# A change to a kernel

A Trainium2 kernel in raw Bass. Each change is traced through the code before it is run; then its result is given, and at the end why.

## The inputs

From the reference program:

~~~python
D_MODEL = 1024
BATCH = 1
SEQ = 256
DEPTH = 2
HEAD_DIM = 64
BLOCK = 128
A_HEADS = 8
A_KV_HEADS = 2
WINDOW = 128
B_HEADS = 8
FOX_BIAS_INIT = 3.0
C_HEADS = 8
IDX_HEADS = 4
IDX_DIM = 64
DSA_TOPK_MAX = 256
D_HEADS = 8
MLA_Q_RANK = 256
MLA_KV_RANK = 128
MLA_NOPE = 64
MLA_ROPE = 32
MLA_V = 64
ROPE_THETA = 10000.0
N_EXPERTS = 16
N_GROUPS = 4
EXPERTS_PER_GROUP = N_EXPERTS // N_GROUPS
TOPK_GROUPS = 1
TOPK_EXPERTS = 2
D_FF_EXPERT = 512
LN_EPS = 1e-5
RMS_EPS = 1e-6
ALPHA = (2 * DEPTH) ** 0.25
BETA = (8 * DEPTH) ** -0.25
N_EVEN = (DEPTH + 1) // 2
N_ODD = DEPTH // 2
MIX_WIDTH = A_HEADS * HEAD_DIM + B_HEADS * HEAD_DIM
EVEN_SIZES = (A_HEADS * HEAD_DIM, A_KV_HEADS * HEAD_DIM, A_KV_HEADS * HEAD_DIM,
              B_HEADS * HEAD_DIM, B_HEADS * HEAD_DIM, B_HEADS * HEAD_DIM, B_HEADS)
EVEN_VALUE_SLOTS = (2, 5)
ODD_VALUE_SLOTS = (2,)
N_SUB = 3
HALF_STEP = 0.5
D_FF = 2816
CONV_WIDTH = 4
EPS = 1e-6
LRU_WIDTH = D_MODEL
LRU_HEADS = 8
LRU_C = 8.0
def setup_inputs(seed=0):
    out = dict(first_inputs(seed))
    for name, value in second_inputs(seed + 1).items():
        if name != "x":
            out[name + "_2"] = value
    return out
def setup_inputs(seed=0):
    import zlib
    import numpy as np
    out = dict(_drawn_inputs(seed))
    spreads = {}
    factors = {'even_b_f': 40.008,
     'even_sinks': 2.713,
     'odd_q_norm': 8.0,
     'odd_kv_norm': 8.0,
     'lru_ba_2': 8.0,
     'lru_bx_2': 8.0,
     'ssd_conv_b_2': 3.327,
     'ssd_d_2': 3.231,
     'mlstm_conv_b_2': 2.97,
     'mlstm_norm_g_2': 2.886,
     'mlstm_skip_2': 4.309}
    for name, (base, spread) in spreads.items():
        noise = np.random.default_rng([zlib.crc32(name.encode()), seed]).standard_normal(out[name].shape)
        drawn = base * np.exp(spread * noise) if base else spread * noise
        out[name] = jnp.asarray(drawn.astype(out[name].dtype))
    for name, factor in factors.items():
        out[name] = (out[name] * factor).astype(out[name].dtype)
    return out
~~~

## The kernel

This version passes the check below. Parts that the changes do not touch are left out, as marked.

~~~python
from contextlib import ExitStack
import numpy as np
import concourse.bass as bass
from concourse import mybir
ALU = mybir.AluOpType
ACT = mybir.ActivationFunctionType
F32 = mybir.dt.float32
F32R = mybir.dt.float32r
AX = mybir.AxisListType
P = 128
T = 256
TT = T // P
D = 1024
KD = D // P
# ... lines 15 to 21 left out
NE, DFE = 16, 512
# ... lines 23 to 33 left out
N_PIECE = 6 * NE
MOD_SLOTS = (2, 5)
X_PARTS = [(0, 1), (1, 1), (2, 2), (4, 2), (6, 2)]
X_OF = [0, 1, 2, 2, 3, 3, 4, 4]
XS = len(X_PARTS)
# ... lines 39 to 42 left out
N_UNIT = 2 * DENSE + NE - DENSE
# ... lines 44 to 59 left out
PC = 256
EVEN_SPANS = [(0, 256), (256, 1024), (1024, 1792), (1792, 2304)]
HYB_SPANS = [(1024, 1792), (1792, 2560), (4096, 4624), (2560, 3328), (3328, 4096), (0, 768), (768, 1024)]
C_ID, C_NEGW, C_NEGC, C_CAUS, C_TRIT, C_BD, C_COS, C_SIN, C_TIE, C_QSC, NCONST = np.cumsum(
# ... lines 64 to 68 left out
        self.name, self.kind, self.n, self.u, self.cb, self.ub, self.v2, self.me = name, kind, n, u, cb, ub, v2, me
# ... lines 70 to 72 left out
        self.pieces, self.used, self.n_proj, self.before = [], [], 0, None
        self.quarter, self.frees, self.after_tile = [], [], {}
class Head:
    def __init__(self, kind, h, scale, at, q, k, v):
        self.kind, self.h, self.scale, self.at, self.q, self.k, self.v = kind, h, scale, at, q, k, v
# ... lines 78 to 86 left out
    for kind, first in GROUPS[name]:
# ... lines 88 to 140 left out
def make_plan(a):
    items, plan = [], []
    def project(r, w, spans=None, pc=PC):
        src = w.rearrange("(k p) n -> p k n", p=P)
        for lo, hi in spans or [(lo, min(lo + PW, w.shape[1])) for lo in range(0, w.shape[1], PW)]:
# ... lines 146 to 148 left out
        r.n_proj = len(r.pieces)
    def by_tile(r):
        whole = [p for p in range(r.n_proj) if r.pieces[p][3] == P]
        r.quarter = [whole.index(p) % 4 if p in whole else None for p in range(r.n_proj)]
        r.frees = [whole[whole.index(p) - 4] if p in whole and whole.index(p) >= 4 else None for p in range(r.n_proj)]
        for p in range(4, r.n_proj):
            q = p + 1 if r.quarter[p] is None else p
            r.after_tile.setdefault(r.frees[q], []).append(p)
        r.frees += [whole[-3], whole[-1]]
    def output(r, w):
        src = w.rearrange("(k p) n -> p k n", p=P)
        for k in range(0, w.shape[0] // P, 4):
            r.pieces += [(len(items), D, k2, D, 2) for k2 in (0, 2)]
            items.append([(a0 * D, (a1 - a0, D), src[:, k + a0:k + a1, :]) for a0, a1 in ((0, 2), (2, 3), (3, 4))])
    u = chunks = units = v2 = moes = steps = splits = norms = used = pieces = 0
    for name in STAGES:
        r = Stage(name=name, kind=name.rstrip("01"), n=len(items), u=u, cb=chunks, ub=units, v2=v2, me=moes)
        r.wb, r.pb, r.sb = used, pieces, splits
# ... lines 167 to 177 stand in the diff
            splits += XS
            u, moes = u + 1, moes + 1
        elif r.kind == "ffn":
            r.layer, r.i, r.sub = int(name[3]), int(name[4]), 2 * int(name[4])
            r.items, r.hs = FFN_G, steps
            items.extend([None] * FFN_G)
            splits += XS
            u, chunks, v2, steps = u + 1, chunks + CH * FFN_G, v2 + 1, steps + 2 * CH * FFN_G
        elif name == "hyb":
# ... lines 187 to 190 left out
            u, v2, splits = u + 1, v2 + 1, splits + XS + KD
        elif name == "mlstm":
# ... lines 193 to 196 left out
            u, v2, splits = u + 1, v2 + 1, splits + XS + KD
# ... lines 198 to 208 left out
        if r.kind in ("even", "moe", "odd"):
# ... lines 210 to 212 left out
    for r, after in zip(work, work[1:]):
        after.before = r
    for r, after in zip(plan, plan[1:]):
        r.scaled_by_pool = r.kind in ("even", "moe", "odd") and after.kind in ("even", "moe", "odd")
    return items, plan, v2
def program(nc, a, out):
    items, plan, v2_end = make_plan(a)
    with ExitStack() as ctx:
        sems = {}
        def S(name):
            if name not in sems:
                sems[name] = ctx.enter_context(nc.semaphore(name))
            return sems[name]
        def sb(name, shape, dt=F32):
# ... lines 227 to 229 left out
        XN = sb("XN", [P, TT, D])
        XT = sb("XT", [P, KD, T])
        ROWB = sb("ROWB", [P, 2, D])
        CON = sb("CON", [P, NCONST])
# ... lines 234 to 249 left out
        WGH, WGL = (sb(n, [P, 2, 2 * KD * P], F32R) for n in ("WGH", "WGL"))
# ... lines 251 to 253 left out
        with nc.sbuf_tensor("AR", [P, NAR], F32) as AR:
            pass
        WDH, WDL = (sb(n, [P, 2, D], F32R) for n in ("WDH", "WDL"))
# ... lines 257 to 259 left out
        FA = sb("FA", [P, 3 * AW])
# ... lines 261 to 309 left out
        SCR = carve(A1 + 5120 + MW, MW)
# ... lines 311 to 416 left out
        AFTER = {r.name: after for r, after in zip(work, work[1:])}
        HYB_TILES = [k for lo, hi in HYB_SPANS for k in range(lo // P, -(-hi // P))]
        TILE_OF = {r.name: [(p, j) for p in range(r.n_proj) for j in range(-(-r.pieces[p][3] // P))]
                   for r in plan if r.name in ("hyb", "mlstm")}
        DT_AT = HYB_TILES.index(36)
        EV_BASE = {"hyb": 0, "mlstm": 37 if any(r.name == "hyb" for r in plan) else 0}
# ... lines 423 to 425 left out
        RG_XD = XN
        LANDS, GU_LANDS, in_slot, gu_slot = [], [], [0] * SLOTS, [0] * SLOTS
        for n, it in enumerate(items):
# ... lines 429 to 431 left out
            LANDS.append(in_slot[n % SLOTS])
            GU_LANDS.append(gu_slot[n % SLOTS])
# ... lines 434 to 440 stand in the diff
            if k == KD:
# ... lines 442 to 448 stand in the diff
            else:
                half, at = r.quarter[p] // 2, r.quarter[p] % 2 * KD * P
                flats = [W[:, half, at:at + KD * P] for W in (WGH, WGL)]
            hi, lo = (W[:, 0:k * w].rearrange("p (k w) -> p k w", k=k) for W in flats)
            return raw, hi, lo
# ... lines 454 to 458 left out
        def down_buffers(r, j):
            b = j % 2
            if exists(r, j, 2):
                return WDH[:, b, :], WDL[:, b, :], HTH[:, b, 0:T], HTL[:, b, 0:T]
            return W3H[:, b * D:(b + 1) * D], W3L[:, b * D:(b + 1) * D], HTH[:, b, T:2 * T], HTL[:, b, T:2 * T]
        def expert_piece(r, p):
            s = p % 6
            raw = ring[:, (r.n + s // 3) % SLOTS, (s % 3) * PIECE:(s % 3 + 1) * PIECE]
            hi, lo = ((WGH[:, 0, :], WGL[:, 0, :]), (WGH[:, 1, :], WGL[:, 1, :]),
# ... lines 468 to 495 left out
        def _(sp):
# ... lines 497 to 500 left out
            def freed(n):
# ... lines 502 to 508 left out
                else:
                    sp.wait_ge(S("piece_lo"), q.pb + sum(1 for x in q.pieces if x[0] <= n))
            for t in range(TT):
                sp.dma_start(X[:, t, :], a["x"][0][t * P:(t + 1) * P, :]).then_inc(S("x_load"), 16)
            def experts(r):
# ... lines 514 to 517 left out
                for p, (i, what, h) in enumerate(MOE_PIECES):
# ... lines 519 to 532 left out
                    raw, _, _ = expert_piece(r, p)
# ... lines 534 to 559 left out
            for t in range(TT):
                sp.wait_ge(S("final"), t + 1)
                sp.dma_start(out[0][t * P:(t + 1) * P, :], XN[:, t, :]).then_inc(S("stored"), 16)
# ... lines 563 to 565 left out
        def _(pool):
# ... lines 567 to 586 left out
            pool.wait_ge(S("piece_hi"), 3)
# ... lines 588 to 624 left out
            for n, r in enumerate(plan):
# ... lines 626 to 631 left out
                if r.name == "odd":
                    if r.n:
                        pool.wait_ge(S("w_used"), r.wb)
                    ld(WUQ, a["odd_w_uq"][0].rearrange("(k p) n -> p k n", p=P), "late_load")
                    ld(WUKV, a["odd_w_ukv"][0], "late_load")
                if r.name == "hyb":
                    if r.n:
                        pool.wait_ge(S("w_used"), r.wb)
# ... lines 640 to 651 left out
                if r.scaled_by_pool:
# ... lines 653 to 656 left out
                    else:
                        pool.wait_ge(S("x_low"), plan[n + 1].sb + XS)
# ... lines 659 to 665 left out
                if r.name == "hyb":
                    pool.wait_ge(S("hyb_made"), 3)
                    for q in range(4):
                        pool.wait_ge(S("tile_out"), EV_BASE["hyb"] + HYB_TILES.index(2 * q + 1) + 1)
# ... lines 670 to 675 left out
                if r.name == "mlstm":
                    pool.wait_ge(S("w_used"), r.wb)
# ... lines 678 to 698 left out
        def _(pe):
# ... lines 700 to 707 left out
            def trn(u, src, between=0):
                if u == 0:
                    pe.wait_ge(S("con_load"), 16)
                for t in range(TT):
                    if t:
                        stream(1, between, XTH[:, 0, 0:P], XTH[:, 0, :])
                    pe.wait_ge(S(f"xn{t}"), u + 1)
                    for j in range(4):
                        for i in range(2):
                            ins = nc.tensor.transpose(PS[:, 4 + j, i * T + t * P:i * T + (t + 1) * P],
                                                      src[:, t, (2 * j + i) * P:(2 * j + i + 1) * P], ID)
                        if t == TT - 1:
                            ins.then_inc(S("xt_ps"), 1)
            def stream(bank, n, w, x):
                for _ in range(n):
                    mm(PS[:, bank, 0:T], w, x, start=True, stop=True)
            def turned_in(r, src):
                stream(4, {"moe": 74 if r.kind == "ffn" else 24, "ffn": 6}.get(r.before.kind, 25),
                       XTH[:, 0, 0:P], XTH[:, 0, :])
                trn(r.u, src, 0 if r.before.kind == "moe" else 3)
                if r.kind == "ffn":
                    gate_row(r, 1)
                    pe.wait_ge(S("hi_gu"), r.cb + 1)
                    stream(3, 8, WGH[:, 0, 0:P], WGH[:, 0, 0:T])
                    return
                pe.wait_ge(S("piece_hi"), r.pb + 1)
                _, hi, _ = piece(r, 0)
                stream(1, 16 if r.kind == "odd" else 10, hi[:, 0, 0:P],
                       hi[:, 0, 0:T] if r.kind == "odd" else hi[:, 0:2, 0:P])
            def keep_warm(bank, n):
                for _ in range(n):
                    nc.tensor.transpose(PS[:, bank, 0:P], ID, ID)
# ... lines 740 to 748 stand in the diff
                halves = last and r.kind in ("hyb", "mlstm")
                parts = [(k, t, (0, 1)) for k, t in (sorted(by_k, key=lambda x: x[1]) if last else by_k)]
                if halves:
                    parts = parts[:2] + [(k, 1, (h,)) for h in range(2) for k in range(2)]
                for n, (k, t, hs) in enumerate(parts):
                    if last and n == 2:
# ... lines 755 to 760 stand in the diff
                                     w_[:, k, 512 * h:512 * h + 512], start=p == r.n_proj and k == 0 and q == 0,
                                     stop=last and k == 1 and q == 2, skip_group_check=True)
                ins.then_inc(S("w_used"), 1)
            def project(r, evac):
                for p in range(r.n_proj):
                    w, i, c0 = r.pieces[p][3], p // 3, PC * (p % 3)
                    if r.kind == "even" and p == 6:
                        forget_gates(r)
                    if r.kind == "even" and p == 8:
# ... lines 770 to 775 stand in the diff
                    _, hi, lo = piece(r, p)
                    by_tile = [(k, t) for t in range(TT) for k in range(KD)]
                    for k, t in sorted(by_tile) if p == 0 else by_tile:
                        if p == 0 and t == 0:
                            pe.wait_ge(S("x_low"), r.sb + X_OF[k] + 1)
                        for q, (x_, w_) in enumerate(((XTH, hi), (XTH, lo), (XTL, hi))):
                            ins = mm(PS[:, 4 * (i % 2) + 2 * t + c0 // 512, c0 % 512:c0 % 512 + w],
                                     x_[:, k, t * P:(t + 1) * P], w_[:, k, :],
                                     start=k == 0 and q == 0, stop=k == KD - 1 and q == 2)
                    ins.then_inc(S("w_used"), 1)
            def first_tiles(r):
                tiles = []
                for f in range(2):
                    p, j = TILE_OF[r.name][f]
                    pe.wait_ge(S("piece_lo"), r.pb + p + 1)
                    tiles.append(tuple(w[:, :, j * P:j * P + P] for w in piece(r, p)[1:]))
                for k in range(KD):
                    pe.wait_ge(S("x_low"), r.sb + X_OF[k] + 1)
                    for f, (hi, lo) in enumerate(tiles):
# ... lines 795 to 797 left out
                        if k == KD - 1:
                            ins.then_inc(S("w_used"), 1)
            def project_tile(r, f, banks):
                p, j = TILE_OF[r.name][f]
                w = min(P, r.pieces[p][3] - j * P)
                if j == 0:
                    pe.wait_ge(S("piece_lo"), r.pb + p + 1)
                if f >= banks:
                    pe.wait_ge(S("tile_out"), EV_BASE[r.name] + f - banks + 1)
                _, hi, lo = piece(r, p)
# ... lines 808 to 811 left out
                ins.then_inc(S("w_used"), 1)
# ... lines 813 to 878 left out
            def forget_gates(r):
                pe.wait_ge(S("small_load"), 16 * N_SMALL)
                pe.wait_ge(S("tm_even"), 1)
                for k in range(KD):
                    ins = mm(PS[0:8, 3, 0:T], WF[:, k, :], XT[:, k, :], start=k == 0, stop=k == KD - 1)
# ... lines 884 to 900 stand in the diff
                pe.wait_ge(S("tm_odd"), 2)
                for h in range(5):
                    for t in range(TT):
# ... lines 904 to 906 left out
                def dots(h):
                    for t, (c0, c1) in enumerate(BLK):
                        ins = mm(PS[:, 4 + h, c0:c1], QIT[0:HD, h, t * P:(t + 1) * P], QIT[0:HD, 4, 0:c1 - c0],
# ... lines 910 to 924 left out
                for t in range(TT):
                    for c0, c1 in ((0, 512), (512, 768)):
                        for k in range(2):
                            ins = mm(PS[:, 2 * t + c0 // 512, 0:c1 - c0], CQT[:, k, t * P:(t + 1) * P],
                                     WUQ[:, k, c0:c1], start=k == 0, stop=k == 1)
# ... lines 930 to 935 left out
                ins.then_inc(S("odd_ps"), 1)
                pe.wait_ge(S("dqkv"), 1)
# ... lines 938 to 946 stand in the diff
                    pe.wait_ge(S("lo_gu"), r.cb + j + 1)
                    if j >= 2:
# ... lines 949 to 951 left out
                    for k, m in sorted(by_half) if j == 0 else by_half:
                        if j == 0 and m == 0:
                            pe.wait_ge(S("x_low"), r.sb + X_OF[k] + 1)
                            if k == 0:
                                pe.wait_ge(S("xt"), 8 * r.u + 2)
                        w = slice((m * KD + k) * P, (m * KD + k + 1) * P)
                        for q, (w_, x_) in enumerate(((WGH, XTH), (WGH, XTL), (WGL, XTH))):
# ... lines 959 to 975 left out
                def down(j):
                    ready(j)
                    rows(j, 0, (0, 1, 2))
                    rows(j, 1, (0, 1, 2)).then_inc(S("w_used"), 1)
                def last_downs(j):
# ... lines 981 to 989 left out
                    rows(j - 2, 1, (1, 2), (1,)).then_inc(S("w_used"), 1)
                    for i in (j - 1, j, j + 1):
                        rows(i, 1, (0, 1, 2), (1,)).then_inc(S("w_used"), 1)
# ... lines 993 to 1031 left out
            def moe(r):
                base, units, picks = N_PIECE * r.me, N_UNIT * r.me, (NE - DENSE) * r.me
# ... lines 1034 to 1067 left out
                def up_all(i, halves=(0, 1)):
                    for h in halves:
                        w = weights(i, "up", h)
                        for t in range(TT):
                            if i == 0 and t == 0:
                                pe.wait_ge(S("x_low"), r.sb + X_OF[4 * h + 3] + 1)
                            if i > 1 and h == 0:
                                pe.wait_ge(S("m_h"), units + unit(i - 1, t) + 1)
# ... lines 1076 to 1081 left out
                def gate_all(i, h):
                    w = weights(i, "gate", h)
                    if h == 0:
                        if i:
                            pe.wait_ge(S("m_htl"), units + unit(i - 1, 1) + 1)
# ... lines 1087 to 1099 left out
                def gate_picked(i):
                    for h in range(2):
                        w = weights(i, "gate", h)
                        if h == 0 and i <= PACK:
                            pe.wait_ge(S("m_htl"), units + unit(i - 1, 1 if i == DENSE else 0) + 1)
                        if h == 0 and i > PACK:
                            pe.wait_ge(S("m_h"), units + unit(i - 1) + 1)
                        ins = expand(4, i, 0, h, w) if i < PACK else expand_packed(4, i, h, w)
                        ins.then_inc(S("m_used"), 1)
                def turned(i, t=0):
                    u = unit(i, t)
                    pe.wait_ge(S("m_h"), units + u + 1)
# ... lines 1112 to 1114 left out
                def down_all(i, halves=(0, 1)):
                    if i == 0:
                        pe.wait_ge(S("m_route"), 5 * r.me + 2)
                    for h in halves:
                        w = weights(i, "down", h)
                        for t in range(TT):
                            u = unit(i, t)
                            pe.wait_ge(S("m_htl"), units + u + 1)
# ... lines 1123 to 1131 left out
                def down_picked(i, h):
                    u = unit(i)
                    if h == 0:
                        pe.wait_ge(S("m_htl"), units + u + 1)
# ... lines 1136 to 1148 left out
                def down_last():
                    u = unit(NE - 1)
                    pe.wait_ge(S("m_htl"), units + u + 1)
# ... lines 1152 to 1161 left out
                def scattered_last():
# ... lines 1163 to 1172 left out
                    ins.then_inc(S("w_used"), 1)
                def gathered(i):
                    pe.wait_ge(S("m_pick"), picks + pair(i)[-1] - DENSE + 1)
                    if i == DENSE:
                        pe.wait_ge(S("x_ready"), r.ln)
                        pe.wait_ge(S("m_h"), units + unit(i - 1, 1) + 1)
# ... lines 1179 to 1186 left out
                def marks(i):
                    if i < DENSE:
                        pe.wait_ge(S("m_htl"), units + unit(i, 1) + 1)
                    elif i < PACK:
                        pe.wait_ge(S("m_h"), units + unit(i) + 1)
# ... lines 1192 to 1214 left out
                def slot(i):
                    if i == 2:
                        pe.wait_ge(S("m_htl"), units + unit(i - 1) + 1)
# ... lines 1218 to 1233 left out
                for k in range(KD):
                    pe.wait_ge(S("xt"), 8 * r.u + k + 1)
# ... lines 1236 to 1287 left out
            def hyb(r):
# ... lines 1289 to 1306 left out
                pe.wait_ge(S("tile_out"), EV_BASE["hyb"] + 37)
# ... lines 1308 to 1370 left out
            def mlstm(r):
# ... lines 1372 to 1378 left out
                for f in range(2, 32):
# ... lines 1380 to 1383 left out
                    if 4 <= f < 20:
                        pe.wait_ge(S("tile_out"), EV_BASE["mlstm"] + f - 3)
# ... lines 1386 to 1391 left out
                pe.wait_ge(S("tile_out"), EV_BASE["mlstm"] + 32)
# ... lines 1393 to 1430 left out
                def values(h):
                    pe.wait_ge(S("pm"), h + 1)
                    pe.wait_ge(S("v2"), 2 * (h + 1))
                    for t in range(TT):
                        for s in range(t + 1):
                            c0 = s * T if t == s else P
                            ins = mm(PS[:, 4, MW + t:MW + t + 1], PM[:, c0:c0 + P], ONES[:, 0:1],
                                     start=s == 0, stop=s == t)
                    for t in range(TT):
                        for s in range(t + 1):
                            c0 = s * T if t == s else P
# ... lines 1442 to 1494 left out
        def _(act):
# ... lines 1496 to 1511 left out
            def summed(t, cols, dst):
                count["xres"] += 1
                act.wait_ge(S("xres"), count["xres"])
                f(XN[:, t, cols], X[:, t, cols], ACT.Square, scale=D ** -0.5, accum_out=dst).then_inc(S("ssq"), 1)
# ... lines 1516 to 1533 left out
            def trn_out(r, u, mod=False, norm=False):
                for k in range(KD):
                    act.wait_ge(S("xt_ps"), 4 * u + k // 2 + 1)
                    src = PS[:, 4 + k // 2, (k % 2) * T:(k % 2 + 1) * T]
                    if mod:
                        i = r.layer * 3 + r.sub
                        f(XT[:, k, :], src, ACT.Identity, scale=MODA[:, i, k:k + 1],
                          bias=MOD[:, r.layer, r.sub * 24 + k:r.sub * 24 + k + 1]).then_inc(S("xt"), 1)
                    elif norm and r is not plan[0]:
                        n = {"moe0": 0, "odd": 1, "moe1": 2}[r.name] * KD + k
                        f(XT[:, k, :], src, ACT.Identity, scale=col("ln_g", n), bias=col("ln_b", n))\
                            .then_inc(S("xt"), 1)
                    else:
                        f(XT[:, k, :], src, ACT.Copy).then_inc(S("xt"), 1)
            def squares(r):
                root_of_squares(r.before.kind != "moe")
            def high(r, p):
                if p >= len(r.pieces):
                    return
                n = r.pieces[p][0]
                act.wait_ge(S(f"w_land{n % SLOTS}"), LANDS[n])
                if r.quarter and p < r.n_proj + 2:
                    if r.frees[p] is not None:
                        act.wait_ge(S("w_used"), r.used[r.frees[p]])
                    elif r.quarter[p] is not None:
                        act.wait_ge(S("gate_up"), r.cb - 1 + r.quarter[p] // 2)
                elif p >= 2:
                    act.wait_ge(S("w_used"), r.used[p - 2])
                elif r.before and r.before.kind == "moe":
                    act.wait_ge(S("m_used"), N_PIECE * (r.before.me + 1) - 2)
                elif r.cb:
# ... lines 1565 to 1579 stand in the diff
            def attention(r, units):
                n = len(units)
                first = {i: g for g, (_, i) in enumerate(GROUPS[r.name])}
                def copies(g):
                    kind, i = GROUPS[r.name][g]
                    w, b = units[i], g % 2
# ... lines 1586 to 1594 left out
                    elif kind == "fox":
                        if i >= 12:
                            act.wait_ge(S("scores"), r.ub + i - 2)
                        for m in range(2):
                            rows = slice(HD * m, HD * m + HD)
                            f(units[i + m].q[0:HD, :], q_[rows, :], ACT.Copy, scale=w.scale).then_inc(S("qk"), 1)
                            f(units[i + m].k[0:HD, :], k_[rows, :], ACT.Copy).then_inc(S("qk"), 1)
# ... lines 1602 to 1633 left out
            def even(r):
# ... lines 1635 to 1637 left out
                for i in range(3):
                    for p in range(3 * i, 3 * i + 3 if i < 2 else 8):
                        high(r, p + 2)
                    act.wait_ge(S("w_used"), r.used[3 * i + 2])
# ... lines 1642 to 1655 left out
            def odd(r):
                trn_out(r, r.u, norm=True)
                for i, w in enumerate((PW, ODD_IN - PW)):
                    for p in range(3 * i, 3 * i + 3 - i):
                        high(r, p + 2)
                    act.wait_ge(S("w_used"), r.used[3 * i + 2])
# ... lines 1662 to 1706 left out
            def expert_high(r, p):
# ... lines 1708 to 1713 left out
                elif p >= 2:
                    act.wait_ge(S("w_used"), r.wb)
                elif r.before:
                    act.wait_ge(S("w_used"), r.before.used[p - 2])
                raw, hi, _ = expert_piece(r, p)
                f(hi, raw, ACT.Copy).then_inc(S("m_hi"), 1)
            def split_high(r, j, gate_up):
                s, b = (r.n + j // CH) % SLOTS, j % 2
                gu, dn = raw_slot(r, j)
                if gate_up:
                    act.wait_ge(S(f"f_land{s}"), GU_LANDS[r.n + j // CH])
                    if j >= 2:
                        act.wait_ge(S("gate_up"), r.cb + j - 1)
                    elif r.before and r.before.kind == "moe":
                        act.wait_ge(S("m_used"), N_PIECE * (r.before.me + 1) - 2)
# ... lines 1729 to 1735 stand in the diff
                    if j >= 2 and exists(r, j, 2):
                        act.wait_ge(S("w_used"), r.wb + j - 1)
                    f(down_buffers(r, j)[0], dn, ACT.Copy).then_inc(S("hi_dn"), 1)
            def hidden_start(r):
                split_high(r, 1, True)
                gate_row_out(r, 1)
                if r.wb:
                    act.wait_ge(S("w_used"), r.wb)
                split_high(r, 0, False)
            def hidden_layer(r):
                modulated = r.name in MOD_TURNS
                after = AFTER[r.name] if r.name in AFTER else None
                for j in range(CH * r.items):
# ... lines 1749 to 1769 left out
            def moe(r):
                base, units, picks = N_PIECE * r.me, N_UNIT * r.me, (NE - DENSE) * r.me
# ... lines 1772 to 1778 left out
                def silu(i, t=0):
                    u = unit(i, t)
                    act.wait_ge(S("m_used"), base + PIECE_AT[i, "gate", 1] + 1)
                    if u >= 2:
                        act.wait_ge(S("m_h"), units + u - 1)
                    f(SGM[:, u % 2, :], PS[:, 4 + t, :], ACT.Silu).then_inc(S("m_unit"), 1)
                def hidden_high(i, t=0):
                    u = unit(i, t)
                    act.wait_ge(S("m_tr"), units + u + 1)
                    f(HTH[:, u % 2, :], PS[:, 4 + t, :], ACT.Copy).then_inc(S("m_unit"), 1)
                def picked_high(i):
                    x0 = (i % 2) * P
                    act.wait_ge(S("m_xg"), picks + pair(i)[-1] - DENSE + 1)
                    if i >= PACK:
                        src, hi, _ = packed_pair(i)
                        f(hi, src, ACT.Copy).then_inc(S("m_xgh"), 2)
# ... lines 1795 to 1817 left out
                def packed_silu(i):
                    act.wait_ge(S("m_tr"), units + unit(i) + 1)
                    f(SGT, PS[:, 4, T:2 * T], ACT.Silu).then_inc(S("m_unit"), 1)
                def packed_high(i):
                    act.wait_ge(S("m_h"), units + unit(i) + 1)
# ... lines 1823 to 1829 left out
                act.wait_ge(S("w_used"), r.wb)
# ... lines 1831 to 1838 left out
                act.wait_ge(S("x_low"), r.sb + XS)
# ... lines 1840 to 1884 left out
                for i in range(PACK, NE):
# ... lines 1886 to 1892 left out
                    after(i, "gate", 1)
                    after(i - 1, "down", 0)
                    sums_high(i - 1)
# ... lines 1896 to 1906 stand in the diff
                trn_out(r, r.u, True)
                hidden_start(r)
                hidden_layer(r)
            def mod(r):
                pass
            def tap(r, f_, raw, banks, dst, w, b, n, i):
                act.wait_ge(S("w_used"), r.wb + f_ + 1)
# ... lines 1914 to 1916 left out
            def tile_out(r, f_, dst, banks):
                act.wait_ge(S("w_used"), r.wb + f_ + 1)
                f(dst, PS[:, f_ % banks, 0:T], ACT.Copy).then_inc(S("tile_out"), 1)
            def hyb(r):
# ... lines 1921 to 1925 left out
                for f_, k in enumerate(HYB_TILES):
# ... lines 1927 to 1943 left out
                    elif k == 36:
                        act.wait_ge(S("w_used"), r.wb + f_ + 1)
# ... lines 1946 to 2008 left out
            def mlstm(r):
# ... lines 2010 to 2030 left out
                for h in range(4):
# ... lines 2032 to 2047 left out
                    for t, (c0, c1) in enumerate(((0, T), (T, MW))):
                        f(EM[:, c0:c1], PS[:, 4, c0:c1], ACT.Exp, bias=GTOK[:, 0, t, h:h + 1]).then_inc(S("em_exp"), 1)
# ... lines 2050 to 2063 left out
        def _(dve):
# ... lines 2065 to 2101 left out
            def low(r, p):
                if p >= len(r.pieces):
                    return
                dve.wait_ge(S("piece_hi"), r.pb + p + 1)
                raw, hi, lo = piece(r, p)
                tt(lo, raw, hi.bitcast(F32), ALU.subtract).then_inc(S("piece_lo"), 1)
            def first_low(r, m):
                if r.kind == "moe":
                    expert_low(r, m)
                elif r.items:
                    split_low(r, m, True)
                else:
                    low(r, m)
            def expert_low(r, p):
# ... lines 2116 to 2118 left out
                raw, hi, lo = expert_piece(r, p)
                tt(lo, raw, hi.bitcast(F32), ALU.subtract).then_inc(S("m_lo"), 1)
            def split_tiles(n, k0, src, m=2):
                V.tensor_copy(XTH[:, k0:k0 + m, :], src).then_inc(S("x_high"), 1)
                dve.wait_ge(S("x_high"), n + 1)
                tt(XTL[:, k0:k0 + m, :], src, XTH[:, k0:k0 + m, :].bitcast(F32), ALU.subtract).then_inc(S("x_low"), 1)
            def residual_norm(r):
# ... lines 2126 to 2137 left out
                for t in range(TT):
                    if t == 0:
                        dve.wait_ge(S("y0"), work.index(r) + 1)
                    else:
                        dve.wait_ge(S("w_used"), r.we)
# ... lines 2143 to 2166 left out
            def begin(r):
                for t in range(TT):
                    inverse(RSTD[:, t:t + 1], SD[:, t:t + 1], r.name, f"begin{t}")
                    ts(XN[:, t, :], X[:, t, :], RSTD[:, t:t + 1]).then_inc(S(f"xn{t}"), 1)
# ... lines 2171 to 2173 left out
            def residual(r):
                dve.wait_ge(S("row"), r.v2 + 1)
                for t, cols in ((0, slice(0, D)), (1, slice(0, 512)), (1, slice(512, D))):
# ... lines 2177 to 2180 left out
                    else:
                        dve.wait_ge(S("w_used"), r.we)
                    c(tt(XN[:, t, cols], PSY[:, t, cols], ROWB[:, 0, cols]))
                    tt(X[:, t, cols], X[:, t, cols], XN[:, t, cols], ALU.add).then_inc(S("xres"), 1)
# ... lines 2185 to 2225 left out
            def even(r):
# ... lines 2227 to 2242 left out
                for p in range(5, 8):
                    low(r, p)
                dve.wait_ge(S("w_used"), r.forget_used)
# ... lines 2246 to 2252 stand in the diff
                ts(CT[0:8, :], NCT[0:8, :], -1.0).then_inc(S("ct"), 1)
                V.tensor_copy(KF[HD:HD + 8, :, :], bc(NCT[0:8, :].unsqueeze(1), (8, 4, T))).then_inc(S("fox_rows"), 1)
                columns()
# ... lines 2256 to 2266 left out
            def rope(dst1, dst2, x1, x2, cos, sin, s4):
                for s_, (x_, y_) in zip(s4, ((x1, cos), (x2, sin), (x1, sin), (x2, cos))):
                    c(tt(s_, x_, y_))
# ... lines 2270 to 2276 stand in the diff
                for p in range(r.n_proj - 1):
                    low(r, p + 2)
                dve.wait_ge(S("tm_odd"), 2)
                for m, (c0, c1) in enumerate(((964, 1220), (1220, 1348))):
                    for t in range(TT):
                        V.tensor_tensor_reduce(((SELM, SCR), (TMPS, TMPS[:, P:]))[m][t][:, 0:c1 - c0], TMO[:, t, c0:c1], TMO[:, t, c0:c1], 1.0 / (c1 - c0), 0.0,
# ... lines 2283 to 2290 left out
                for h in range(4):
                    dve.wait_ge(S("odd_relu"), h + 1)
                    z = (LG, PB)[h // 2][:, h % 2, :]
                    for t, (c0, c1) in enumerate(BLK):
                        before = CON[:, C_CAUS + c0:C_CAUS + c1] if h == 0 else SCR[:, c0:c1]
# ... lines 2296 to 2387 left out
            def split_low(r, j, gate_up):
                b = j % 2
                gu, dn = raw_slot(r, j)
                if gate_up:
                    dve.wait_ge(S("hi_gu"), r.cb + j + 1)
                    high = WGH[:, b, :].bitcast(F32).rearrange("p (k f) -> p k f", f=P)
                    tt(WGL[:, b, :].rearrange("p (k f) -> p k f", f=P), gu, high, ALU.subtract).then_inc(S("lo_gu"), 1)
                else:
                    dve.wait_ge(S("hi_dn"), r.cb + j + 1)
                    high, low_, _, _ = down_buffers(r, j)
                    tt(low_, dn, high.bitcast(F32), ALU.subtract).then_inc(S("lo_dn"), 1)
# ... lines 2399 to 2413 left out
            def hidden_layer(r):
                turn = MOD_TURNS.get(r.name)
                def hidden(j):
# ... lines 2417 to 2423 left out
                    if j >= 2 and exists(r, j, 2):
                        dve.wait_ge(S("w_used"), r.wb + j - 1)
                    _, _, hh, hl = down_buffers(r, j)
# ... lines 2427 to 2448 left out
                        split_low(r, j + 1, False)
                    if q is not None:
                        mod_product(q + 1)
# ... lines 2452 to 2459 stand in the diff
                base, units, picks = N_PIECE * r.me, N_UNIT * r.me, (NE - DENSE) * r.me
                sums = (NE - DENSE + 1) * r.me
                turn = MOD_TURNS[r.name]
                def after(i, what, h):
                    expert_low(r, PIECE_AT[i, what, h] + 4)
                def hidden(i, t=0):
# ... lines 2466 to 2468 left out
                    elif i < DENSE:
# ... lines 2470 to 2475 left out
                    if u >= 2:
                        dve.wait_ge(S("m_tr"), units + u - 1)
# ... lines 2478 to 2484 left out
                def picked_low(i):
                    x0 = (i % 2) * P
                    dve.wait_ge(S("m_xgh"), picks + pair(i)[-1] - DENSE + 1)
                    if i >= PACK:
                        src, hi, lo = packed_pair(i)
                        tt(lo, src, hi.bitcast(F32), ALU.subtract).then_inc(S("m_xgl"), 2)
# ... lines 2491 to 2589 left out
                for i in range(PACK, NE):
# ... lines 2591 to 2596 left out
                    marks(i)
                    after(i - 1, "down", 0)
                    sums_low(i - 1)
# ... lines 2600 to 2605 stand in the diff
                residual_norm(r)
            def ffn(r):
                begin(r)
                split_x(r)
                first_low(r, 1)
# ... lines 2611 to 2630 left out
            def hyb(r):
# ... lines 2632 to 2641 left out
                for f_, k in enumerate(HYB_TILES):
                    for p in r.after_tile.get(f_, []) if f_ != DT_AT + 1 else []:
                        low(r, p)
                    if 8 <= k < 16:
                        dve.wait_ge(S("tile_out"), EV_BASE["hyb"] + f_ + 1)
                        conv4(XL[:, k - 8, :], RAW[:, k % 2, :], "lru_conv_w_2", "lru_conv_b_2", 8, k - 8, "conv")
                    if 24 <= k < 36:
                        dve.wait_ge(S("tile_out"), EV_BASE["hyb"] + f_ + 1)
# ... lines 2650 to 2658 left out
                    if f_ == DT_AT:
# ... lines 2660 to 2667 left out
                        dve.wait_ge(S("tile_out"), EV_BASE["hyb"] + DT_AT + 1)
# ... lines 2669 to 2740 left out
                def normed(g):
                    inverse(H2_RS[:, g, :], H2_RS[:, g, :], "hyb", g)
                    for k in range(4 * g, 4 * g + 4):
                        c(stt(ZH[:, k, :], ZH[:, k, :], col("ssd_norm_g_2", k), H2_RS[:, g, :], ALU.mult, ALU.mult))
                        if k % 2 == 1:
                            dve.wait_ge(S("w_used"), r.used[r.n_proj + k // 2])
                            split_tiles(r.sb + XS + KD // 2 + k // 2, k - 1, ZH[:, k - 1:k + 1, :])
                normed(0)
                mean_square(1)
                low(r, r.n_proj + 5)
# ... lines 2751 to 2756 stand in the diff
                c(V.memset(XM[:, :, 0:3], 0.0))
                split_x(r)
                low(r, 2)
                low(r, 3)
                for k in range(16):
                    low(r, k + 4)
                    dve.wait_ge(S("tile_out"), EV_BASE["mlstm"] + k + 1)
# ... lines 2764 to 2796 left out
                def out_split(q):
                    low(r, r.n_proj + q + 2)
                    dve.wait_ge(S("w_used"), r.used[r.n_proj + q])
                    split_tiles(r.sb + XS + KD // 2 + q, 2 * q, ZM[:, KD + 2 * q:KD + 2 * q + 2, :])
                probs(0)
                for h in range(4):
# ... lines 2803 to 2835 left out
                    if h == 2:
                        for k in range(0, KD, 2):
                            split_tiles(r.sb + XS + k // 2, k, ZM[:, k:k + 2, :])
                for q in range(1, 4):
# ... lines 2840 to 2845 stand in the diff
                dve.wait_ge(S("late_load"), 80)
                for t in range(TT):
                    inverse(RSTD[:, t:t + 1], SD[:, t:t + 1], "final", f"begin{t}")
                    stt(XN[:, t, :], X[:, t, :], RSTD[:, t:t + 1], ROWB[:, 1, :], ALU.mult, ALU.mult)\
# ... lines 2850 to 2856 left out
            for r in plan:
                {"even": even, "odd": odd, "moe": moe, "mod": mod, "ffn": ffn, "hyb": hyb, "mlstm": mlstm}[r.kind](r)
# ... lines 2859 to 2876 left out
~~~

## The check

Each version is built for the chip and then run in the instruction-level simulator with its race detector on. The run must end, and the outputs must be finite and agree with the reference within bounds. A version can fail by a data race, a semaphore race, a deadlock, NaN or inf, wrong values, a read of memory that it has not written, or a refusal by the build. The simulator fills memory that was never written with NaN and refuses most reads of bytes that still belong to an earlier tile.

## Change 1, to the kernel above

~~~diff
--- before.py
+++ after.py
@@ -167,11 +167,11 @@
         if name == "even":
             project(r, a["even_w_in"][0], EVEN_SPANS)
             output(r, a["w_o"][0])
-            u, units, splits = u + 2, units + 16, splits + XS + KD // 2
+            u, units, splits = u + 2, units + 16, splits + 2 * XS
         elif name == "odd":
             project(r, a["odd_w_in"][0])
             output(r, a["w_o"][1])
-            u, units, splits = u + 2, units + 16, splits + XS + KD // 2
+            u, units, splits = u + 2, units + 16, splits + 2 * XS
         elif r.kind == "moe":
             r.layer = int(name[-1])
             items.extend([None] * MOE_G)
@@ -434,7 +434,7 @@
         def exists(r, j, ahead):
             return j + ahead < CH * r.items
         def early(r):
-            return bool(r.before and r.before.items)
+            return bool(r.before) and (r.before.items or r.before.kind in ("hyb", "mlstm") or r.before.name in ("moe0", "moe1"))
         def piece(r, p):
             n, width, c, w, k = r.pieces[p]
             b = (p + len(r.pieces)) % 2
@@ -442,7 +442,9 @@
                 raw = ring[:, n % SLOTS, 0:KD * width].rearrange("p (k w) -> p k w", k=KD)[:, :, c:c + w]
             else:
                 raw = ring[:, n % SLOTS, 0:4 * D].rearrange("p (k w) -> p k w", k=4)[:, c:c + k, :]
-            if not r.quarter or p >= r.n_proj:
+            if r.quarter and p == r.n_proj + 6:
+                flats = [W.rearrange("p b d -> p (b d)") for W in (WDH, WDL)]
+            elif not r.quarter or p >= r.n_proj:
                 flats = [W[:, b, :] for W in (WGH, WGL)]
             elif r.quarter[p] is None:
                 flats = [WTH, WTL]
@@ -740,9 +742,17 @@
             def out_rows(r, half=0):
                 for q in range(4):
                     out_piece(r, r.n_proj + 4 * half + q, 2 * q, r.sb + XS + KD // 2 * half)
-            def out_piece(r, p, k0, split):
+            def turned_out(r):
+                trn(r.u + 1, XN)
+                pe.wait_ge(S("piece_hi"), r.pb + r.n_proj + 1)
+                _, hi, _ = piece(r, r.n_proj)
+                stream(0, 4, hi[:, 0, 0:P], hi[:, 0, 0:T])
+                for q in range(4):
+                    out_piece(r, r.n_proj + q, 2 * q, r.sb + XS, X_OF)
+            def out_piece(r, p, k0, split, parts_of=None):
                 pe.wait_ge(S("piece_lo"), r.pb + p + 1)
-                pe.wait_ge(S("x_low"), split + k0 // 2 + 1)
+                if not parts_of:
+                    pe.wait_ge(S("x_low"), split + k0 // 2 + 1)
                 _, hi, lo = piece(r, p)
                 last = p == len(r.pieces) - 1
                 by_k = [(k, t) for k in range(2) for t in range(TT)]
@@ -755,6 +765,8 @@
                         ins.then_inc(S("y0"), 1)
                     if halves and n == 4:
                         ins.then_inc(S("y_half"), 1)
+                    if parts_of and t == 0:
+                        pe.wait_ge(S("x_low"), split + parts_of[k0 + k] + 1)
                     for q, (x_, w_) in enumerate(((XTH, hi), (XTH, lo), (XTL, hi))):
                         for h in hs:
                             ins = mm(PSY[:, t, 512 * h:512 * h + 512], x_[:, k0 + k, t * P:(t + 1) * P],
@@ -770,6 +782,8 @@
                         pe.wait_ge(S("tm_even"), 2)
                         columns()
                         pe.wait_ge(S("forget"), 1)
+                    if c0 == 0 and i == 1:
+                        pe.wait_ge(S("xt"), 8 * (r.u + 1))
                     if c0 == 0 and i >= 2:
                         pe.wait_ge(S(evac), i - 1)
                     pe.wait_ge(S("piece_lo"), r.pb + p + 1)
@@ -884,17 +898,13 @@
                 ins.then_inc(S("w_used"), 1)
             def even(r):
                 trn(r.u, X)
-                pe.wait_ge(S("xt"), 8 * (r.u + 1))
                 project(r, "tm_even")
                 pe.wait_ge(S("cols"), ROW_TILES)
                 pe.wait_ge(S("tm_even"), 3)
                 attention(r, units_of("even"))
-                trn(r.u + 1, XN)
-                pe.wait_ge(S("xt"), 8 * (r.u + 2))
-                out_rows(r)
+                turned_out(r)
             def odd(r):
                 turned_in(r, X)
-                pe.wait_ge(S("xt"), 8 * (r.u + 1))
                 project(r, "tm_odd")
                 pe.wait_ge(S("tm_odd"), 1)
                 keep_warm(3, 8)
@@ -938,9 +948,7 @@
                 keep_warm(3, 14)
                 pe.wait_ge(S("odd_made"), 2)
                 attention(r, units_of("odd"))
-                trn(r.u + 1, XN)
-                pe.wait_ge(S("xt"), 8 * (r.u + 2))
-                out_rows(r)
+                turned_out(r)
             def hidden_layer(r):
                 turn = MOD_TURNS.get(r.name)
                 def gate_up(j):
@@ -1565,15 +1573,18 @@
                     act.wait_ge(S("gate_up"), r.cb - 1 + (p + len(r.pieces)) % 2)
                 raw, hi, _ = piece(r, p)
                 f(hi, raw, ACT.Copy).then_inc(S("piece_hi"), 1)
-            def prepare(r):
+            def prepare(r, part=None):
                 if r.kind == "moe":
                     expert_high(r, 0)
                     expert_high(r, 1)
                 elif r.items:
-                    split_high(r, 0, True)
+                    if part != 1:
+                        split_high(r, 0, True)
                 else:
-                    high(r, 0)
-                    high(r, 1)
+                    if part != 1:
+                        high(r, 0)
+                    if part != 0:
+                        high(r, 1)
             def gate_row_out(r, bank=6):
                 act.wait_ge(S("row_ps"), r.v2 + 1)
                 f(ROWB[:, 0, :], PS[:, bank:bank + 2, :].rearrange("p j n -> p (j n)"), ACT.Copy).then_inc(S("row"), 1)
@@ -1729,7 +1740,7 @@
                     elif r.before and r.before.items:
                         act.wait_ge(S("gate_up"), r.cb + j - 1)
                     elif r.before:
-                        act.wait_ge(S("w_used"), r.before.used[j - 2])
+                        act.wait_ge(S("w_used"), r.before.used[(-4, -1)[j]])
                     f(WGH[:, b, :].rearrange("p (k f) -> p k f", f=P), gu, ACT.Copy).then_inc(S("hi_gu"), 1)
                 else:
                     act.wait_ge(S(f"w_land{s}"), LANDS[r.n + j // CH])
@@ -1896,11 +1907,14 @@
                     packed_silu(i)
                     after(i - 1, "down", 1)
                     packed_high(i)
+                prepare(AFTER[r.name], 0)
                 sums_high_last()
-                prepare(AFTER[r.name])
+                prepare(AFTER[r.name], 1)
                 norm_roots(r)
             def ffn(r):
                 if r.name in MOD_TURNS:
+                    if r.before.kind == "hyb":
+                        act.wait_ge(S("w_used"), r.before.used[-2])
                     mod_load(r, 0)
                     mod_load(r, 1)
                 squares(r)
@@ -2246,7 +2260,7 @@
                 ts(SPW[0:8, 0, :], PS[0:8, 3, 0:T], -1.0, BF[0:8, 0:1], ALU.mult, ALU.subtract).then_inc(S("forget"), 1)
                 dve.wait_ge(S("forget"), 1)
                 def last_low(k):
-                    if k == 1:
+                    if k == 7:
                         low(r, 8)
                 softplus(SPW[0:8, 5, :], *[SPW[0:8, k, :] for k in range(5)], beside=last_low)
                 c(V.tensor_tensor_scan(NCT[0:8, :], ONES[0:8, :], SPW[0:8, 5, :], 0.0, ALU.mult, ALU.add))
@@ -2270,7 +2284,6 @@
                 c(tt(dst1, s4[0], s4[1], ALU.subtract))
                 c(tt(dst2, s4[2], s4[3], ALU.add))
             def odd(r):
-                first_low(r, 0)
                 split_x(r)
                 first_low(r, 1)
                 V.memset(QK[96:P, :, :], 0.0)
@@ -2452,8 +2465,7 @@
             def hidden_start(r):
                 split_low(r, 0, False)
             def split_x(r, again=False):
-                parts = [(k, 2) for k in range(0, KD, 2)] if again else X_PARTS
-                for n, (k, m) in enumerate(parts):
+                for n, (k, m) in enumerate(X_PARTS):
                     dve.wait_ge(S("xt"), 8 * (r.u + again) + k + m)
                     split_tiles(r.sb + XS * again + n, k, XT[:, k:k + m, :], m)
             def moe(r):
@@ -2600,6 +2612,7 @@
                     packed_hidden(i)
                     after(i - 1, "down", 1)
                     packed_low(i)
+                first_low(AFTER[r.name], 0)
                 sums_low_last()
                 if r.me:
                     modulation(r)
@@ -2751,6 +2764,7 @@
                 normed(1)
                 low(r, r.n_proj + 6)
                 low(r, r.n_proj + 7)
+                first_low(AFTER[r.name], 0)
                 residual(r)
             def mlstm(r):
                 begin(r)
@@ -2840,6 +2854,7 @@
                     out_split(q)
                 low(r, r.n_proj + 6)
                 low(r, r.n_proj + 7)
+                first_low(AFTER[r.name], 0)
                 modulation(r)
                 residual(r)
             def final():
~~~

### Trace

1. Hunks in order.
- `make_plan`: even and odd count `2 * XS` x-splits instead of `XS + KD // 2` (10 for 9).
- `early`: also true when the stage before is hyb, mlstm, moe0 or moe1.
- `piece`: for a by-tile stage, p == n_proj+6 lives in WDH/WDL instead of WGH/WGL half b.
- `turned_out`, `out_piece`: transposes u+1, four warm matmuls into bank 0, `x_low` waits per k.
- `project`: the full `xt` wait moves from before p=0 to i == 1. even and odd drop both `xt` waits.
- `prepare(part)`, the moe tail, and `split_high` waiting on `used[(-4, -1)[j]]`.
- ffn: a wait on `used[-2]` before `mod_load` after hyb.
- DVE: `last_low` at k == 7, odd loses `first_low(r, 0)`, `split_x` always uses X_PARTS, and moe, hyb and mlstm call `first_low(AFTER, 0)`.

2. Split counts. With `again`, parts (0,1),(1,1),(2,2),(4,2),(6,2) raise `x_low` from sb+5 to sb+10. `split_tiles` is given `r.sb + XS * again + n` and waits for `x_high` n+1, so the last n+1 is sb+10, which equals the next stage's sb. PE waits `split + X_OF[k0+k] + 1` with split sb+5: k=0 gives sb+6, k=3 gives sb+8, k=7 gives sb+10. Each part covers both t, so waiting only at t == 0 is enough. The last piece is sorted by t and still meets (0,0) and (1,0) first. The totals agree with `2 * XS`.

3. Does `project` now overwrite transposes not yet copied out? `trn` writes banks 4 to 7. Piece group i=0 uses `4 * (i % 2) + 2 * t + c0 // 512`, which is banks 0 to 3. Group i=1 (p=3, c0=0) is the first in 4 to 7, and it now waits `xt` 8*(u+1), when ACT has copied all eight tiles. Odd has five projection pieces, so it meets p=3 too. At p=0 each `x_low` implies the `xt` of that part. `forget_gates` reads XT at p=6, after the p=3 wait. No exposed access remains.

4. The same question for the output, where the wait on `xt` 8*(u+2) is gone. PSY must lie away from 4 to 7. `turned_in` streams into bank 4 before the residual's `xn`, and `trn` streams into bank 1 once `xn0` has come; both fit PSY on banks 0 to 3, though its definition is left out. By the last output piece PE has waited for all five parts, hence all `xt`, so a later stage cannot reach uncopied banks. The new `stream(0, 4, ...)` comes after `xn0` and `xn1` of u+1, which follow the normalised attention outputs, and after `piece_hi` pb+n_proj+1 for its operand. `hi[:, 0, 0:T]` is 256 of a row of 1024, in range. Attention's last bank reads are partly left out; nothing printed shows one outliving `xn1`.

5. The new home of p = n_proj+6. WDH is [P, 2, 1024]; flattened it holds 2048, and k*w = 2*1024 = 2048. Its dtype is F32R as for WGH, and raw and lo have the same shape. ACT writes it after `w_used` reaches `used[n_proj+4]`, so every down matmul of the previous ffn is done on PE. DVE writes WDL after `piece_hi`. The next ffn refills down buffers after `w_used` r.wb, when that piece has been read. Does WDH overlay live hyb or mlstm data? AR is closed just before WDH is allocated, so arena views may share its bytes; the carve offsets are left out, so this is not settled on the page.

6. `split_high` at j=0 waits `used[-4]`. Parity b = (p+len) % 2 puts len-4 and len-2 in half 0, and len-2 is n_proj+6, now in WDH. So len-4 is the last reader of WGH/WGL half 0. At j=1 half 1 was last read by len-1, and `used[-1]` is waited. Both halves agree. `mod_load` used to follow the `used[-2]` wait; the added wait restores it for hyb. Whether an ffn after mlstm has a mod turn is in left-out `MOD_TURNS`; mlstm itself calls `modulation`, which suggests it has none.

7. Is `first_low` of the next stage run exactly once? For odd the explicit call is removed and moe0 supplies it. For ffn after moe1, hyb or mlstm, the call now sits in the earlier stage and `early` is true; its user in the left-out lines presumably skips the second. hyb and mlstm follow ffns, where `early` was already true. `prepare(…, 0)` plus `prepare(…, 1)` issues `high(0)` and `high(1)` once each for odd, and `split_high(0)` once for ffn.

8. Can the moe tail deadlock? ACT's `prepare(AFTER, 0)` waits `m_used` at N_PIECE*(me+1)-2, i.e. 94 of 96. The loop trails down behind gate by one expert, so the two outstanding pieces are down of expert 15. ACT has already issued `packed_high(15)`. DVE runs `packed_low(15)` before `first_low`, so expert 15's `m_htl` does not wait on the new call. Pieces 92 and 93, the last in WGH halves 0 and 1, are within the 94. Raw slots are freed by `m_lo`, with `expert_low` running four pieces ahead, so the landing does not depend on the tail. No cycle is visible.

9. hyb and mlstm tails: DVE's `first_low` waits `hi_gu` cb+1. ACT needs `used[-4]`, which needs pieces up to n_proj+4, whose lows are done. The ffn landing needs `piece_lo` through n_proj+5, also done before. ACT's `prepare` line in these stages is left out, but it must precede ffn's `squares`, as ffn itself never issues j=0.

10. `last_low` at k == 7: `low(r, 8)` needs `high(8)`, which waits `used[6]`; PE runs p=6 and p=7 without the softplus result. The new call is therefore safe if softplus's callback reaches 7. If it never did, PE would hang on `piece_lo`. The softplus body is left out, so this remains a residual doubt.

11. Weighing: counts, banks and buffer parities all balance. The riskiest new access is piece n_proj+6 in WDH, closed against PE reuse by `used[n_proj+4]` before and by r.wb after; only the arena overlay is unseen. The second doubt is k == 7. No printed line leads to a failure, so a pass is forecast.

Verdict before the run: it passes the check (chance of passing: 75 in 100).

### Result

The version passed the check. It also gave the right result on a Trainium2 chip.

## Why change 1 passed

A near version failed with a data race:

~~~text
RaceCondition: Single-core race (core 0)
WRITE(FA) without proper synchronization with prior op READ(AR) which is DVE instruction #1389, but this WRITE is only synchronized with DVE instructions through #1382. The current op is SDMA packets on HWDGE queue of Activation (qActDynamicHW) engines 0,1,2,3,4,5,6,7,8,9,10,11,12,13,14,15 (#87 on engine 0).
[cut]
~~~

From that version to this one:

~~~diff
--- before.py
+++ after.py
@@ -1914,4 +1914,6 @@
             def ffn(r):
                 if r.name in MOD_TURNS:
+                    if r.before.kind == "hyb":
+                        act.wait_ge(S("w_used"), r.before.used[-2])
                     mod_load(r, 0)
                     mod_load(r, 1)
~~~

The tightest place is `mod_load` in `ffn` after hyb. ACT queues DMAs there that, by the message, write FA, whose bytes overlap AR, which DVE still reads late in hyb.

Before the change, `split_high` at j=0 waited `r.before.used[j - 2]`, i.e. `used[-2]`. The change relaxes it to `used[-4]`, enough for WGH/WGL half 0 because piece n_proj+6 moved to WDH/WDL. The added `act.wait_ge(S("w_used"), r.before.used[-2])` keeps the old order for the DMA.

Hyb has eight output pieces, so `used[-2]` is piece n_proj+6. PE starts that piece only after `piece_lo` pb+n_proj+7, raised by `low(r, r.n_proj + 6)`, which DVE runs after `normed(1)`. `used[-4]` is piece n_proj+4, whose low comes before `low(r, r.n_proj + 5)`, hence before `normed(1)`.

The near version lacks only this wait. Its DMA was ordered with DVE through #1382, while #1389 still read AR; likely a read of `H2_RS` in `normed(1)`, which the message does not name.

The rule comes from the code and the message: a DMA into shared bytes that another engine reads needs a wait that covers their last reader.

The trace in hindsight. The forecast was right. Step 6 decided it: it saw `mod_load` lose the `used[-2]` wait and the new line restore it. It did not trace that wait through `piece_lo` to DVE, and step 11 called WDH the riskiest access.

One count in step 3 is false: odd has six projection pieces, not five. ACT's `odd` waits `r.used[3 * i + 2]`, which is `used[5]` for the second group, and five pieces of at most 256 columns could not reach column 1348 of TMO. The step's conclusion stands, since p=3 is met either way.

Steps 4, 5 and 10 rested on left-out lines (attention's bank reads, carve offsets, the softplus body). So did the guesses on `MOD_TURNS` in step 6, the guard and stage order in step 7, raw-slot freeing in step 8, and ACT's `prepare` line in step 9. The pass settles the WDH overlay and k == 7 doubts for this run. Step 5's thought of arena bytes being shared is what the near run shows, for FA rather than WDH.

To carry over. When a semaphore wait is relaxed because one buffer moved, list the later instructions on that queue that relied on it, DMAs into overlaid memory included, and trace the remaining wait to the last reader of those bytes.
